# A change to a kernel

A Trainium2 kernel in raw Bass. Each change is traced through the code before it is run; then its result is given, and at the end why.

## The inputs

From the reference program:

~~~python
D_MODEL = 2048
BATCH = 1
SEQ = 256
DEPTH = 1
ATT_HEADS = 16
ATT_KV_HEADS = 2
ATT_HEAD_DIM = 64
ATT_WIDTH = ATT_HEADS * ATT_HEAD_DIM
ATT_KV_WIDTH = ATT_KV_HEADS * ATT_HEAD_DIM
WINDOW = 128
ATT_BLOCK = 128
ROPE_DIM = ATT_HEAD_DIM // 4
ROPE_THETA = 500000.0
M_HEADS = 4
M_QK_DIM = 128
M_V_DIM = 256
M_QK_WIDTH = M_HEADS * M_QK_DIM
M_WIDTH = M_HEADS * M_V_DIM
M_CHUNK = 64
CONV_WIDTH = 4
D_FF = 5632
NORM_EPS = 1e-6
NEG_INF = -1e30
N_MOD = 9
PROJ_SIZES = (ATT_WIDTH, ATT_KV_WIDTH, ATT_KV_WIDTH,
              2 * M_QK_WIDTH, M_WIDTH,
              M_HEADS, M_HEADS, M_WIDTH,
              2 * D_MODEL)
PROJ_OUT = sum(PROJ_SIZES)
kernel_name = "hybrid_swa_mlstm_macaron_adaln"
_drawn_inputs = setup_inputs
def setup_inputs(seed: int = 0) -> dict:
    key = jax.random.key(seed)
    ks = jax.random.split(key, 24)
    f32 = jnp.float32
    D = D_MODEL
    def nrm(k, shape, scale):
        return jax.random.normal(k, shape, f32) * scale
    x = nrm(ks[0], (BATCH, SEQ, D), 1.0)
    c = nrm(ks[1], (BATCH, D), 1.0)
    offset = jax.random.randint(ks[2], (BATCH, 1), 0, 4096, dtype=jnp.int32)
    positions = (offset + jnp.arange(SEQ, dtype=jnp.int32)[None, :]).astype(jnp.int32)
    return {
        'x': x,
        'c': c,
        'positions': positions,
        'w_ada': nrm(ks[3], (DEPTH, D, N_MOD * D), 0.5 * D ** -0.5),
        'b_ada': nrm(ks[4], (DEPTH, N_MOD * D), 0.02),
        'norm1_g': 1.0 + nrm(ks[5], (DEPTH, D), 0.02),
        'ffn1_w_in': nrm(ks[6], (DEPTH, D, 2 * D_FF), D ** -0.5),
        'ffn1_w_out': nrm(ks[7], (DEPTH, D_FF, D), D_FF ** -0.5),
        'norm2_g': 1.0 + nrm(ks[8], (DEPTH, D), 0.02),
        'w_in': nrm(ks[9], (DEPTH, D, PROJ_OUT), D ** -0.5),
        'conv_w': nrm(ks[10], (DEPTH, CONV_WIDTH, 2 * M_QK_WIDTH), CONV_WIDTH ** -0.5),
        'conv_b': nrm(ks[11], (DEPTH, 2 * M_QK_WIDTH), 0.02),
        'b_igate': nrm(ks[12], (DEPTH, M_HEADS), 0.1),
        'b_fgate': jnp.linspace(3.0, 6.0, M_HEADS, dtype=f32)[None, :] + nrm(ks[13], (DEPTH, M_HEADS), 0.1),
        'sinks': nrm(ks[14], (DEPTH, ATT_HEADS), 1.0),
        'mlstm_norm_g': 1.0 + nrm(ks[15], (DEPTH, M_WIDTH), 0.02),
        'w_att_up': nrm(ks[16], (DEPTH, ATT_WIDTH, D), ATT_WIDTH ** -0.5),
        'w_mlstm_up': nrm(ks[17], (DEPTH, M_WIDTH, D), M_WIDTH ** -0.5),
        'w_out': nrm(ks[18], (DEPTH, D, D), D ** -0.5),
        'norm3_g': 1.0 + nrm(ks[19], (DEPTH, D), 0.02),
        'ffn2_w_in': nrm(ks[20], (DEPTH, D, 2 * D_FF), D ** -0.5),
        'ffn2_w_out': nrm(ks[21], (DEPTH, D_FF, D), D_FF ** -0.5),
        'final_g': 1.0 + nrm(ks[22], (D,), 0.02),
    }
def setup_inputs(seed=0):
    import zlib
    import numpy as np
    out = dict(_drawn_inputs(seed))
    spreads = {}
    factors = {'b_ada': 3.692,
     'norm1_g': 8.0,
     'norm2_g': 8.0,
     'conv_b': 200.0,
     'b_igate': 200.0,
     'sinks': 64.0,
     'mlstm_norm_g': 173.365,
     'norm3_g': 24.266,
     'final_g': 22.374,
     'conv_w': 4.383}
    for name, (base, spread) in spreads.items():
        noise = np.random.default_rng([zlib.crc32(name.encode()), seed]).standard_normal(out[name].shape)
        drawn = base * np.exp(spread * noise) if base else spread * noise
        out[name] = __import__('jax').numpy.asarray(drawn.astype(out[name].dtype))
    for name, factor in factors.items():
        out[name] = (out[name] * factor).astype(out[name].dtype)
    return out
~~~

## The kernel

This version passes the check below. Parts that the changes do not touch are left out, as marked.

~~~python
from contextlib import ExitStack
import numpy as np
import concourse.bass as bass
from concourse import mybir
F32 = mybir.dt.float32
F32R = mybir.dt.float32r
I32 = mybir.dt.int32
ALU = mybir.AluOpType
ACT = mybir.ActivationFunctionType
AX = mybir.AxisListType
P = 128
NC = 512
RING = 4
ADA_RING = 4
ADA_W = 1024
EPS = 1e-6
NEG = -1e30
ROPE_THETA = 500000.0
WINDOW = 128
TWO_PI_A = 6.28125
TWO_PI_B = float(np.float32(np.floor((2 * np.pi - 6.28125) * 2 ** 20) / 2 ** 20))
TWO_PI_C = float(2 * np.pi - 6.28125 - TWO_PI_B)
ROUND_MAGIC = 12582912.0
class Phase:
    def __init__(self, n, per, c0, a0, b0, nat0):
        self.n, self.per, self.c0, self.a0, self.b0, self.nat0 = n, per, c0, a0, b0, nat0
def build(nc, x, c, positions, w_ada, b_ada, norm1_g, ffn1_w_in, ffn1_w_out, norm2_g, w_in,
          conv_w, conv_b, b_igate, b_fgate, sinks, mlstm_norm_g, w_att_up, w_mlstm_up, w_out,
          norm3_g, ffn2_w_in, ffn2_w_out, final_g, out):
    T, D = x.shape[1], x.shape[2]
    TT = T // P
    KD = D // P
    FF = ffn1_w_out.shape[1]
    HQ = sinks.shape[1]
    ATT = w_att_up.shape[1]
    HD = ATT // HQ
    MH = b_igate.shape[1]
    MW = w_mlstm_up.shape[1]
    MV = MW // MH
    MQK2 = conv_w.shape[2]
    DK = MQK2 // (2 * MH)
    CONV = conv_w.shape[1]
    KVW = (w_in.shape[2] - ATT - MQK2 - 2 * MW - 2 * MH - 2 * D) // 2
    KV = KVW // HD
    OK = ATT
    OV = OK + KVW
    OM = OV + KVW
    OMV = OM + MQK2
    OI = OMV + MW
    OF = OI + MH
    OO = OF + MH
    OG = OO + MW
    ROT = HD // 4
    HALF = ROT // 2
    assert TT == 2 and KD == 16 and DK == P and WINDOW == P and MV == 2 * P and KV == 2
    PARTS = (4, 4, 3)
    assert sum(PARTS) * NC == FF
    plan = {}
    total = [0, 0, 0, 0]
    def plan_phase(name, iters, chunks, a, b, nat=0):
        plan[name] = Phase(iters, chunks, *total)
        for k, more in enumerate((iters * chunks, a, b, nat)):
            total[k] += more
    def plan_ffn(f):
        for p, g in enumerate(PARTS):
            plan_phase(f"ffn{f}_in{p}", g, 8, g, 0, g)
            plan_phase(f"ffn{f}_out{p}", 4, 4, 2, 2)
    plan_ffn(1)
    plan_phase("proj", 4, 8, 4, 4)
    plan_phase("rest", 1, 4, 1, 0)
    plan_phase("gates", 4, 8, 4, 4)
    plan_phase("up", 4, 4, 4, 4, 4)
    plan_phase("wout", 4, 4, 2, 2)
    plan_ffn(2)
    REST_W = OG - 8 * NC
    ADA = {"start0": ("pair", 0), "start1": ("pair", 2), "ffn1_in0": ("pair", 4), "ffn1_out0": ("one", 6),
           "ffn1_in1": ("pair", 7), "ffn1_out1": ("one", 9), "ffn1_in2": ("late", 10), "ffn1_out2": ("one", 11),
           "proj": ("pair", 12), "up": ("one", 14), "wout": ("one", 15), "ffn2_in0": ("pair", 16)}
    ada_first = {}
    flush_at = []
    tiles_of = []
    t = 0
    for name, (kind, first) in ADA.items():
        ada_first[name] = t
        halves = 2 if kind == "pair" else 1
        t += halves * KD
        flush_at.append((first, halves))
        tiles_of.append(t)
    def flush_no(half_row):
        return next(k for k, (first, n) in enumerate(flush_at) if first <= half_row < first + n)
    def ada_tile(name, i, j):
        kind, first = ADA[name]
        if kind == "pair":
            return ada_first[name] + 8 * i + j, first + j % 2, 4 * i + j // 2
        if kind == "one":
            return ada_first[name] + 4 * i + j, first, 4 * i + j
        if isinstance(i, int) and i == 0:
            return None
        return ada_first[name] + 8 * (i - 1) + j, first, 8 * (i - 1) + j
    GROUPS_AT = {3: (0, 1, 2), 4: (3,), 5: (4,), 6: (5,), 7: (6, 7)}
    FIRST_AT = {0: (0, 1), 1: (2,), 2: (3,), 8: (4, 5), 9: (6,), 10: (7,)}
    FIRST_TILES = {5: range(4), 6: (4, 5), 7: (6, 7)}
    START1_TILES = {4: range(3), 5: range(3, 6), 6: range(6, 9), 7: range(9, 32)}
    FIRST_CHUNKS = (0, 1, 4, 5, 2, 3, 6, 7)
    ROW = (0, 2, 1, 3, *range(4, 18))
    SH1, SC1, GT1, SH2, SC2, GT2, SH3, SC3, GT3 = range(9)
    with ExitStack() as ctx:
        def sb(name, shape, dt=F32):
            return ctx.enter_context(nc.sbuf_tensor(name, shape, dt))
        def psum(name, shape):
            return ctx.enter_context(nc.psum_tensor(name, shape, F32))
        def sem(name):
            return ctx.enter_context(nc.semaphore(name))
        h = sb("h", [P, TT, D])
        with nc.sbuf_tensor("raw", [P, RING, 4, NC], F32) as raw:
            pass
        lo = sb("lo", [P, RING, 4, NC], F32R)
        hi = sb("hi", [P, RING, 2, NC], F32R)
        act_hi = sb("act_hi", [P, KD, T], F32R)
        act_lo = sb("act_lo", [P, KD, T], F32R)
        def shared(*groups):
            out = []
            for g in groups:
                with ExitStack() as inner:
                    out.append([inner.enter_context(nc.sbuf_tensor(*t)) for t in g])
            size = max(sum(int(np.prod(t[1][1:])) for t in g) for g in groups)
            sb("at_" + groups[0][0][0], [P, size])
            return out
        (ada_w,), (s_sb, p_t, q_st, q_t, k_g, mq_t, w_sb, a_t) = shared(
            [("ada_w", [P, ADA_RING, ADA_W], F32)],
            [("s_sb", [P, 2, 3 * P], F32), ("p_t", [P, 2, 3, P], F32), ("q_st", [P, TT, 2 * HD], F32),
             ("q_t", [HD, 2, T], F32), ("k_g", [HD, T], F32), ("mq_t", [P, 2, T], F32), ("w_sb", [P, 3 * P], F32),
             ("a_t", [P, 3, P], F32)])
        (ada_acc,), (r_row, dgm) = shared(
            [("ada_acc", [P, 2, ADA_W], F32)],
            [("r_row", [P, MH, T], F32), ("dgm", [P, TT, MH, P], F32)])
        (buf_a, buf_b), (k_t, xpad, rope_t), (par_in, bada_in) = shared(
            [("buf_a", [P, TT, NC], F32), ("buf_b", [P, TT, NC], F32)],
            [("k_t", [HD, KV, T], F32), ("xpad", [P, 2, CONV - 1 + T], F32),
             ("rope_t", [P, 4, (HQ + KV) * HALF], F32)],
            [("par_in", [P, P], F32), ("bada_in", [P, 2, P], F32)])
        ident = sb("ident", [P, P])
        ones = sb("ones", [P, P])
        tri = sb("tri", [P, P])
        mask = sb("mask", [P, 2 * P])
        dg = sb("dg", [P, TT, P])
        par = sb("par", [P, P])
        bada = sb("bada", [P, 9 * KD])
        cond = sb("cond", [P, KD])
# ... lines 150 to 160 left out
        with ExitStack() as inner:
            hid_hi = inner.enter_context(nc.sbuf_tensor("hid_hi", [P, KD, T], F32R))
            hid_lo = inner.enter_context(nc.sbuf_tensor("hid_lo", [P, KD, T], F32R))
            pad = inner.enter_context(nc.sbuf_tensor("pad", [P, 1024], F32))
            gt_row = inner.enter_context(nc.sbuf_tensor("gt_row", [P, D], F32))
            fin_row = inner.enter_context(nc.sbuf_tensor("fin_row", [P, D], F32))
# ... lines 167 to 260 left out
        PAR = {}
# ... lines 262 to 271 left out
        NPAR = sum(r[1] for r in par_rows)
        assert NPAR <= P
        bada_rows = b_ada.rearrange("a (k p) -> (a k) p", p=P)
        NB = 9 * KD
        x_tok = x.rearrange("a (t p) d -> (a p) t d", p=P)
        out_tok = out.rearrange("a (t p) d -> (a p) t d", p=P)
        wada = w_ada.rearrange("a (k p) n -> p (a k) n", p=P)
        w_ffn_in = {1: ffn1_w_in.rearrange("a (k p) n -> p (a k) n", p=P),
                    2: ffn2_w_in.rearrange("a (k p) n -> p (a k) n", p=P)}
        w_ffn_out = {1: ffn1_w_out.rearrange("a (k p) n -> p (a k) n", p=P),
                     2: ffn2_w_out.rearrange("a (k p) n -> p (a k) n", p=P)}
        w_in_k = w_in.rearrange("a (k p) n -> p (a k) n", p=P)
        w_att_k = w_att_up.rearrange("a (k p) n -> p (a k) n", p=P)
        w_m_k = w_mlstm_up.rearrange("a (k p) n -> p (a k) n", p=P)
        w_out_k = w_out.rearrange("a (k p) n -> p (a k) n", p=P)
        def over(eng, n, body):
            body(0, True)
            if n > 1:
                with eng.Fori(1, n) as i:
                    body(i, False)
        block = ctx.enter_context(nc.Block())
        @block.sync
        def _(sp):
            off = 0
            for src, n, row in par_rows:
                sp.dma_start(par_in[row:row + n, :], src).then_inc(params_in, 16)
            sp.dma_start(bada_in[:, 0, :], bada_rows[0:P, :]).then_inc(params_in, 16)
            sp.dma_start(bada_in[0:NB - P, 1, :], bada_rows[P:NB, :]).then_inc(params_in, 16)
            def load_ada(name, i, j):
                what = ada_tile(name, i, j)
                if what is None:
                    return
                tile, half_row, kt = what
                if not (isinstance(tile, int) and tile < ADA_RING):
                    sp.wait_ge(ada_done, tile - (ADA_RING - 1))
                sp.dma_start(ada_w[:, j % ADA_RING, :],
                             wada[:, bass.ds(kt, 1), ROW[half_row] * ADA_W:(ROW[half_row] + 1) * ADA_W])\
                    .then_inc(ada_in[j % ADA_RING], 16)
            def load(ph, i, j, src, kn, w=NC):
                cidx = ph.c0 + ph.per * i + j
                if not (isinstance(cidx, int) and cidx < RING):
                    sp.wait_ge(unit_used, 2 * (cidx - (RING - 1)))
                sp.dma_start(raw[:, j % RING, 0:kn, 0:w], src).then_inc(raw_in[j % RING], 16)
            def ffn_chunk(name, i, g, pos, j):
                src = w_ffn_in[int(name[3])][:, (j % 4) * 4:(j % 4) * 4 + 4, bass.ds(g * NC + (j // 4) * FF, NC)]
                load(plan[name], i, pos, src, 4)
            sp.dma_start(pos_i[:, :], positions.rearrange("a (t p) -> (a p) t", p=P),
                         allow_slow_non_contiguous=True).then_inc(rows_in, 16)
            sp.dma_start(sink_row[:, :], sinks.broadcast_to([P, HQ])).then_inc(rows_in, 16)
            sp.dma_start(gb_row[:, 0, :], b_igate.broadcast_to([P, MH])).then_inc(rows_in, 16)
            sp.dma_start(gb_row[:, 1, :], b_fgate.broadcast_to([P, MH])).then_inc(rows_in, 16)
            sp.dma_start(h[:, :, :], x_tok).then_inc(x_in, 16)
            ffn_chunk("ffn1_in0", 0, 0, 0, FIRST_CHUNKS[0])
            over(sp, 4, lambda i, first: [load_ada("start0", i, j) for j in range(8)])
            for pos in (1, 2, 3):
                ffn_chunk("ffn1_in0", 0, 0, pos, FIRST_CHUNKS[pos])
            over(sp, 4, lambda i, first: [load_ada("start1", i, j) for j in range(8)])
            def load_ffn(f):
                g0 = 0
                for p, ng in enumerate(PARTS):
                    name = f"ffn{f}_in{p}"
                    def ffn_in(i, first, name=name, g0=g0):
                        for j in range(8):
                            if first and name == "ffn1_in0":
                                if j >= 4:
                                    ffn_chunk(name, 0, 0, j, FIRST_CHUNKS[j])
                                    for tile in FIRST_TILES.get(j, ()):
                                        load_ada(name, 0, tile)
                                continue
                            ffn_chunk(name, i, i + g0, j, j)
                            if name in ADA:
                                load_ada(name, i, j)
                    over(sp, ng, ffn_in)
                    name = f"ffn{f}_out{p}"
                    def ffn_out(b, first, name=name, g0=g0, ng=ng):
                        for j in range(4):
                            src = w_ffn_out[f][:, g0 * 4 + j * ng:g0 * 4 + (j + 1) * ng, bass.ds(b * NC, NC)]
                            load(plan[name], b, j, src, ng)
                            if name in ADA:
                                load_ada(name, b, j)
                    over(sp, 4, ffn_out)
                    g0 += ng
            load_ffn(1)
            def proj_pair(name, col0):
                def body(i, first):
                    for j in range(8):
                        src = w_in_k[:, (j % 4) * 4:(j % 4) * 4 + 4,
                                     bass.ds(i * (2 * NC) + (col0 + (j // 4) * NC), NC)]
                        load(plan[name], i, j, src, 4)
                        if name in ADA:
                            load_ada(name, i, j)
                over(sp, 4, body)
            proj_pair("proj", 0)
            for j in range(4):
                load(plan["rest"], 0, j, w_in_k[:, j * 4:j * 4 + 4, 8 * NC:OG], 4, REST_W)
            proj_pair("gates", OG)
            def up(i, first):
                for j in range(4):
                    w = w_att_k if j < 2 else w_m_k
                    load(plan["up"], i, j, w[:, (j % 2) * 4:(j % 2) * 4 + 4, bass.ds(i * NC, NC)], 4)
                    if not first:
                        load_ada("up", i, j)
                if first:
                    sp.wait_ge(o_ok, HQ // 2)
                    sp.wait_ge(m_num, MH)
                    for j in range(4):
                        load_ada("up", i, j)
            over(sp, 4, up)
            def wout(i, first):
                for j in range(4):
                    load(plan["wout"], i, j, w_out_k[:, j * 4:j * 4 + 4, bass.ds(i * NC, NC)], 4)
                    load_ada("wout", i, j)
# ... lines 384 to 408 left out
        def m_cols(hd, qk):
            cs = OM + qk * (MQK2 // 2) + hd * DK
            return proj[:, :, cs:cs + DK]
        def units(chunks, kn):
            for j in range(chunks):
                for half in (0, 1):
                    n = min(2, kn - 2 * half)
                    yield j, half, j * kn + 2 * half, n
        @block.tensor
        def _(pe):
# ... lines 419 to 432 left out
            def transposes(nb):
                pe.wait_ge(nat_ok, nb + 1)
                for b in (0, 1):
                    for ft in (0, 1):
                        for tt in range(TT):
                            mm = pe.transpose(px[:, b, ft * T + tt * P:ft * T + (tt + 1) * P],
                                              buf_b[:, tt, (2 * b + ft) * P:(2 * b + ft + 1) * P], ident[:, :])
                    mm.then_inc(nat_tr, 1)
# ... lines 441 to 452 left out
            def gate_rows(n):
                pe.wait_ge(gt_diag, n + 1)
                for q in range(4):
                    if q >= 2:
                        pe.wait_ge(gt_ok, 4 * n + q - 1)
                    pe.matmul((pr, pm)[q % 2][:, :], ones[:, :], gt_row[:, q * NC:(q + 1) * NC],
                              start=True, stop=True).then_inc(gt_mm, 1)
# ... lines 460 to 504 left out
            def norm_group(n, g):
                if g == 0:
                    pe.wait_ge(diag_ok, n + 1)
                turn(g, (0, 8, 24)[n] + g, lambda tt, k: h[:, tt, k * P:(k + 1) * P], True)
            def first_body(ph):
                norm_group(0, 0)
                norm_group(0, 1)
                for n_ in range(16):
                    j, half = FIRST_CHUNKS[n_ // 2], n_ % 2
                    g = 2 * (j % 4) + half
                    if n_ == 8:
# ... lines 516 to 523 left out
            def ffn(f):
                for p, ng in enumerate(PARTS):
                    name = f"ffn{f}_in{p}"
                    ph = plan[name]
                    n = 0 if f == 1 else 2
                    if name == "ffn1_in1":
                        flush(6)
                    if name == "ffn1_in2":
                        flush(9)
                    if name == "ffn2_in0":
                        flush(15)
                    def body(i, first):
                        if first and name == "ffn1_in0":
                            first_body(ph)
                            return
                        in_body(ph, i, first, True, turn_group=(lambda g: norm_group(n, g)) if first and p == 0 else None,
                                g0=(0, 8, 24)[n])
                    over(pe, ng, body)
                    name = f"ffn{f}_out{p}"
                    done = {"ffn1_out0": 4, "ffn1_out1": 7, "ffn1_out2": 10, "ffn2_out0": 16}.get(name)
                    if done is not None:
                        flush(done)
                    out_phase(plan[name], ng, ph.nat0 + ng - 1, gate={"ffn1_out0": 0, "ffn2_out0": 2}.get(name))
            pe.wait_ge(consts, 2)
            pe.wait_ge(params_in, 16 * (len(par_rows) + 2))
# ... lines 549 to 599 left out
            def q_turn(n):
                pe.wait_ge(q_in, n + 1)
                for tt in range(TT):
                    mm = pe.transpose(px[:, 0, tt * P:(tt + 1) * P], q_st[:, tt, :], ident[:, :])
                mm.then_inc(q_mm, 1)
# ... lines 605 to 612 left out
            def p_turn(n):
                pe.wait_ge(p_ok, n + 1)
                for hh in (0, 1):
                    for b in range(3):
                        mm = pe.transpose(px[:, hh, b * P:(b + 1) * P], s_sb[:, hh, b * P:(b + 1) * P], ident[:, :])
                mm.then_inc(pt_mm, 1)
# ... lines 619 to 666 left out
            def out_group(g):
                if g == 4:
                    pe.wait_ge(m_out, MH)
                if g == 0:
                    pe.wait_ge(o_ok, HQ // 2)
                turn(g, 16 + g, lambda tt, k: proj[:, tt, k * P:(k + 1) * P] if k < 8
                     else proj[:, tt, OMV + (k - 8) * P:OMV + (k - 7) * P], False)
            def up(i, first):
                if first:
                    out_group(0)
                    out_group(1)
                for n_, (j, half, k0, n) in enumerate(units(4, 4)):
                    if n_ == 0:
                        pe.wait_ge(pa_free, ph.a0 + i)
                    if n_ == 4:
                        if not first:
                            transposes(ph.nat0 + i - 1)
                        pe.wait_ge(pb_free, ph.b0 + i)
                    if first:
                        pe.wait_ge(xt_lo, 16 + n_ + 1)
                    unit(ph, i, j, half, k0, n, act_hi, act_lo, pa if n_ < 4 else pb, n_ % 4 == 0, n_ % 4 == 3)
                    if first and n_ < 6:
                        out_group(n_ + 2)
# ... lines 690 to 694 left out
        def _(act):
            steps = [0]
            def link(ins):
                steps[0] += 1
                ins.then_inc(act_step, 1)
                act.wait_ge(act_step, steps[0])
            def split(ph, i, j, half, n, w=NC):
                u = 2 * (ph.c0 + ph.per * i + j) + half
                if half == 0:
                    act.wait_ge(raw_in[j % RING], 16 * (ph.c0 // RING + (ph.per // RING) * i + j // RING + 1))
                if not (isinstance(u, int) and u < 4):
                    act.wait_ge(unit_used, u - 3)
                act.copy(hi[:, (2 * j + half) % 4, 0:n, 0:w], raw[:, j % RING, 2 * half:2 * half + n, 0:w])\
                    .then_inc(hi_done, 1)
            def nat_evac_at(nb, slot):
                for b in (0, 1):
                    act.wait_ge(consts, 2)
                    act.wait_ge(nat_tr, 2 * nb + b + 1)
                    k = 4 * slot + 2 * b
                    act.copy(hid_hi[:, bass.ds(k, 2), :], px[:, b, :].rearrange("p (k t) -> p k t", k=2))\
                        .then_inc(nat_hi, 1)
# ... lines 716 to 720 left out
                    if n_ == 3 and not first and evac_b:
                        evac_b(i - 1)
                    if n_ == (15 if first and ph.c0 == 0 else 11):
                        evac_a(i)
                        if nat and not first:
                            nat_evac_at(ph.nat0 + i - 1, i - 1)
                    if step:
                        step(n_)
            def squares(h_blocks, b):
                act.wait_ge(h_ok, h_blocks)
                for tt in range(TT):
                    ins = act.activation(buf_b[:, tt, :], h[:, tt, b * NC:(b + 1) * NC], ACT.Square,
                                         accum_out=ss4[:, tt, b:b + 1])
                ins.then_inc(ss_ok, 1)
            def out_phase(ph, kn, nat_last, gate=None, scale=1.0, sq=None):
                for b in range(4):
                    for n_, (j, half, k0, n) in enumerate(units(4, kn)):
                        split(ph, b, j, half, n)
                        if b == 0 and n_ == 7:
                            nat_evac_at(nat_last, kn - 1)
                        if b == 1 and n_ == 3 and gate is not None:
                            for q in range(4):
                                act.wait_ge(gt_mm, 4 * gate + q + 1)
                                act.activation(gt_row[:, q * NC:(q + 1) * NC], (pr, pm)[q % 2][:, :],
                                               ACT.Copy, scale=scale).then_inc(gt_ok, 1)
                        if b > 0 and n_ == 5 and sq is not None:
                            squares(sq + b, b - 1)
            def turn_affine(g, count, scale, bias):
                act.wait_ge(xt_mm, count + 1)
                if count >= 2:
                    act.wait_ge(xt_lo, count - 1)
                if scale is None:
                    act.copy(buf_a[:, g % 2, :], px[:, g % 2, :]).then_inc(xt_f, 1)
                    return
                for k in (0, 1):
                    kt = 2 * g + k
                    ins = act.activation(buf_a[:, g % 2, k * T:(k + 1) * T], px[:, g % 2, k * T:(k + 1) * T],
                                         ACT.Identity, scale=scale(kt), bias=bias(kt))
                ins.then_inc(xt_f, 1)
            def root(n):
                act.wait_ge(rt_ok, 2 * n + 1)
                act.activation(st[:, 2, :], st[:, 1, :], ACT.Sqrt).then_inc(rt_ok, 1)
            def norm(n, h_blocks, sh, g0, n_):
                if n_ == (3 if n > 0 else 0):
                    if n > 0:
                        squares(h_blocks, 3)
                    root(n)
                    act.wait_ge(diag_ok, n + 1)
                for g in (FIRST_AT if n == 0 else GROUPS_AT).get(n_, ()):
                    if (n, g) == (0, 4):
                        act.wait_ge(gain_ok, 1)
                    turn_affine(g, g0 + g, lambda k: gain[:, k:k + 1], lambda k: mod[:, sh * KD + k:sh * KD + k + 1])
            def silu(k):
                def run(i):
                    first = isinstance(i, int) and k.nat0 + i == 0
                    act.wait_ge(unit_used, 2 * (k.c0 + k.per * i) + (12 if first else 8))
                    if not (isinstance(i, int) and k.nat0 + i == 0):
                        act.wait_ge(nat_ok, k.nat0 + i)
                    act.activation(buf_a[:, :, :], pa[:, :, :], ACT.Silu).then_inc(pa_free, 1)
                return run
            def ffn(f, mid):
                for p, ng in enumerate(PARTS):
                    ph = plan[f"ffn{f}_in{p}"]
                    over(act, ng, lambda i, first: in_body(ph, i, first, silu(ph), None, True,
                                                           mid=mid if p == 0 else None))
                    name = f"ffn{f}_out{p}"
                    out_phase(plan[name], ng, ph.nat0 + ng - 1,
                              gate={"ffn1_out0": 0, "ffn2_out0": 2}.get(name), scale=0.5,
                              sq=(8 if f == 1 else 24) if p == 2 else None)
            act.wait_ge(par_ok, 1)
            act.activation(cond[:, :], par[:, PAR["c"]:PAR["c"] + KD], ACT.Silu).then_inc(cond_ok, 1)
            act.wait_ge(rope_ang, 1)
            act.activation(ang[:, 6:8, :, :], ang[:, 4:6, :, :], ACT.Sin).then_inc(trig_ok, 1)
            act.wait_ge(x_in, 16)
            act.wait_ge(bada_ok, 1)
            for b in range(3):
                for tt in range(TT):
                    ins = act.activation(buf_b[:, tt, :], h[:, tt, b * NC:(b + 1) * NC], ACT.Square,
                                         accum_out=ss4[:, tt, b:b + 1])
                link(ins)
            for tt in range(TT):
                ins = act.activation(buf_b[:, tt, :], h[:, tt, 3 * NC:], ACT.Square, accum_out=ss4[:, tt, 3:4])
            ins.then_inc(ss_ok, 4)
            ffn(1, lambda n_: norm(0, None, SH1, 0, n_))
            def evac(ph, bank, free, after, dst, func, c0):
                def run(i):
                    act.wait_ge(consts, 2)
                    act.wait_ge(unit_used, 2 * (ph.c0 + ph.per * i) + after)
                    act.activation(dst[:, :, bass.ds(i * (2 * NC) + c0, NC)], bank[:, :, :], func)\
                        .then_inc(free, 1)
                return run
            ph = plan["proj"]
            copy_a = evac(ph, pa, pa_free, 8, proj, ACT.Copy, 0)
            copy_b = evac(ph, pb, pb_free, 16, proj, ACT.Copy, NC)
            def proj_step(n_):
                if n_ == 9:
                    act.wait_ge(kt_mm, 1)
                    act.copy(k_t[:, :, :], pr[0:HD, :].rearrange("p (g t) -> p g t", g=KV)).then_inc(kt_ok, 1)
                if n_ in (8, 10, 12, 14):
                    hd = (n_ - 8) // 2
                    act.wait_ge(m_tr, hd + 1)
                    if hd > 0:
                        act.wait_ge(m_conv, hd)
                    act.copy(xpad[:, :, CONV - 1:], px[:, hd % 2, :].rearrange("p (a t) -> p a t", a=2))\
                        .then_inc(m_pad, 1)
            over(act, 3, lambda i, first: in_body(ph, i, first, copy_a, copy_b, False,
                                                  mid=lambda n_: norm(1, 12, SH2, 8, n_)))
            in_body(ph, 3, False, copy_a, copy_b, False, step=proj_step)
            rp = plan["rest"]
            for n_, (j, half, k0, n) in enumerate(units(4, 4)):
                split(rp, 0, j, half, n, REST_W)
                if n_ == 1:
                    act.wait_ge(g_abs, 1)
                    link(act.activation(m_st[:, 10:12, :], m_st[:, 8:10, :], ACT.Exp, scale=-1.0))
                    act.activation(m_st[:, 8:10, :], m_st[:, 10:12, :], ACT.Ln, bias=1.0).then_inc(g_ln, 1)
                if n_ == 3:
                    copy_b(3)
                if n_ == 5:
                    act.wait_ge(m_conv, MH)
                    for hd in range(MH):
                        for qk in (0, 1):
                            cb = PAR["conv_b"] + qk * MH + hd
                            dst = m_cols(hd, qk)
                            ins = act.activation(dst, dst, ACT.Silu, bias=par[:, cb:cb + 1])
                    ins.then_inc(m_qk, 1)
            act.wait_ge(g_row, 1)
            act.copy(r_row[:, :, 0:P], pr[:, :].rearrange("p (a t) -> p a t", a=MH))
            act.copy(r_row[:, :, P:T], pm[:, :].rearrange("p (a t) -> p a t", a=MH)).then_inc(g_rowok, 1)
            gp = plan["gates"]
            def rest_evac(n_):
                if n_ != 3:
                    return
                act.wait_ge(unit_used, 2 * rp.c0 + 8)
                act.copy(proj[:, :, 8 * NC:OG], pa[:, :, 0:REST_W]).then_inc(pa_free, 1)
            def pair_in(n):
                act.wait_ge(rope_ok, 1)
                if not (isinstance(n, int) and n == 0):
                    act.wait_ge(q_mm, n)
                act.copy(q_st[:, :, :], proj[:, :, bass.ds(n * (2 * HD), 2 * HD)]).then_inc(q_in, 1)
            def pair_q(n, g):
                act.wait_ge(q_mm, n + 1)
                act.copy(q_t[:, 0, :], px[0:HD, 0, 0:T])
                act.copy(k_g[:, :], k_t[:, g, :])
                act.copy(q_t[:, 1, :], px[HD:2 * HD, 0, 0:T]).then_inc(q_ok, 1)
            def pair_exp(n):
                act.wait_ge(mx_ok, n + 1)
                act.activation(m_st[:, 6, :], m_st[:, 5, :], ACT.Exp)
                for hh in (0, 1):
                    for b, cols in ((0, slice(0, P)), (1, slice(P, 3 * P))):
                        o = 2 * b + hh
                        ins = act.activation(s_sb[:, hh, cols], s_sb[:, hh, cols], ACT.Exp,
                                             bias=m_st[:, 4, o:o + 1], accum_out=m_st[:, 7, o:o + 1])
                ins.then_inc(p_ok, 1)
            def pair_pt(n):
                act.wait_ge(pt_mm, n + 1)
                act.copy(p_t[:, :, :, :], px[:, :, 0:3 * P].rearrange("p a (b t) -> p a b t", b=3))\
                    .then_inc(pt_ok, 1)
            def heads_step(i, n_):
                if n_ == 0:
                    pair_in(2 * i)
                    act.wait_ge(m_qk, 1)
                    for qk in (0, 1):
                        src = proj[:, :, bass.ds(i * DK + (OM + qk * (MQK2 // 2)), DK)]
                        ins = act.copy(mq_t[:, qk, :].rearrange("p (t c) -> p t c", t=TT), src)
                    ins.then_inc(m_q, 1)
                if n_ == 3:
                    pair_q(2 * i, i // 2)
                if n_ == 4:
                    act.wait_ge(m_max, i + 1)
                    act.activation(w_sb[:, 0:P], w_sb[:, 0:P], ACT.Exp, bias=m_st[:, 12, 0:1])
                    act.activation(w_sb[:, P:3 * P], w_sb[:, P:3 * P], ACT.Exp, bias=m_st[:, 12, 1:2])
                    act.activation(m_st[:, 13, 0:2], m_st[:, 13, 2:4], ACT.Exp).then_inc(m_w, 1)
                if n_ == 5:
                    pair_in(2 * i + 1)
                if n_ == 6:
                    pair_exp(2 * i)
                if n_ == 7:
                    act.wait_ge(m_at, i + 1)
                    act.copy(a_t[:, :, :], pr[:, 0:3 * P].rearrange("p (b t) -> p b t", b=3)).then_inc(m_atok, 1)
                if n_ == 8:
                    pair_pt(2 * i)
                if n_ == 10:
                    pair_q(2 * i + 1, i // 2)
                if n_ == 12:
                    act.wait_ge(m_h, i + 1)
                    for tt in range(TT):
                        ins = act.activation((w_sb, s_sb[:, 0, :])[tt][:, 0:MV], proj[:, tt, bass.ds(i * MV + OMV, MV)],
                                             ACT.Square, accum_out=h_sq[:, 0, tt, bass.ds(i, 1)])
                    ins.then_inc(m_ss, 1)
                if n_ == 14:
                    pair_exp(2 * i + 1)
                if n_ == 15:
                    pair_pt(2 * i + 1)
            graw_a = evac(gp, pa, pa_free, 8, gates, ACT.Copy, 0)
            graw_b = evac(gp, pb, pb_free, 16, gates, ACT.Copy, NC)
            over(act, 4, lambda i, first: in_body(gp, i, first, graw_a, graw_b, False, mid=rest_evac,
                                                  step=lambda n_: heads_step(i, n_)))
            ph = plan["up"]
            def m_group(g):
                turn_affine(g, 16 + g, lambda k: par[:, PAR["mg"] + k - 8:PAR["mg"] + k - 7], lambda k: 0.0)
            def up(i, first):
                for n_, (j, half, k0, n) in enumerate(units(4, 4)):
                    split(ph, i, j, half, n)
                    if first and n_ == 1:
                        act.wait_ge(m_var, 1)
                        act.activation(h_sq[:, 2, :, :], h_sq[:, 1, :, :], ACT.Sqrt).then_inc(m_rt, 1)
                        act.activation(proj[:, :, OO:OG], proj[:, :, OO:OG], ACT.Sigmoid).then_inc(proj_ok, 1)
                    if first:
                        for g in GROUPS_AT.get(n_, ()):
                            if g < 4:
                                turn_affine(g, 16 + g, None, None)
                            else:
                                m_group(g)
                    if first and n_ == 3:
                        graw_b(3)
                    if n_ == (7 if first else 3):
                        if first:
                            act.wait_ge(pa_free, gp.a0 + 4)
                            act.wait_ge(pb_free, gp.b0 + 4)
                        for c0 in (0, D):
                            g_ = gates[:, :, bass.ds(i * NC + c0, NC)]
                            act.activation(g_, g_, ACT.Sigmoid).then_inc(gate_sig, 1)
                if not first:
                    nat_evac_at(ph.nat0 + i - 1, i - 1)
            over(act, 4, up)
            out_phase(plan["wout"], 4, ph.nat0 + 3, gate=1, sq=12)
            ffn(2, lambda n_: norm(2, 16, SH3, 24, n_))
            squares(28, 3)
            root(3)
        @block.vector
        def _(dve):
            steps = [0]
            def link(ins):
                steps[0] += 1
                ins.then_inc(dve_step, 1)
                dve.wait_ge(dve_step, steps[0])
            def split(ph, i, j, half, n, w=NC):
                u = 2 * (ph.c0 + ph.per * i + j) + half
                dve.wait_ge(hi_done, u + 1)
                s = slice(2 * half, 2 * half + n)
                dve.tensor_tensor(lo[:, j % RING, s, 0:w], raw[:, j % RING, s, 0:w],
                                  hi[:, (2 * j + half) % 4, 0:n, 0:w].bitcast(F32), ALU.subtract)\
                    .then_inc(lo_done, 1)
            def ada(name, i, j):
                what = ada_tile(name, i, j)
                kind = ADA[name][0]
                if what is None:
                    if j == 0:
                        dve.wait_ge(flushed, flush_no(ADA[name][1] - 2) + 1)
                        dve.memset(ada_acc[:, ADA[name][1] % 2, :], 0.0).then_inc(ada_zero, 1)
                    return
                tile, half_row, kt = what
                dve.wait_ge(ada_in[j % ADA_RING], 16 * ada_use(name, i, j))
                wt = ada_w[:, j % ADA_RING, :]
                acc = ada_acc[:, half_row % 2, :]
                if isinstance(kt, int) and kt == 0:
                    if half_row > 1:
                        dve.wait_ge(flushed, flush_no(half_row - 2) + 1)
                    dve.tensor_scalar(acc, wt, cond[:, 0:1], None, ALU.mult).then_inc(ada_done, 1)
                    return
                dve.wait_ge(ada_done, tile - 1 if kind == "pair" else tile)
                if kind == "late":
                    dve.wait_ge(ada_zero, 1)
                dve.scalar_tensor_tensor(out=acc, in0=wt, scalar=cond[:, bass.ds(kt, 1)], in1=acc,
                                         op0=ALU.mult, op1=ALU.add).then_inc(ada_done, 1)
            def ada_use(name, i, j):
                tiles = 4 if ADA[name][0] == "one" else 8
                it = i - 1 if ADA[name][0] == "late" else i
                return ada_first[name] // ADA_RING + (tiles // ADA_RING) * it + j // ADA_RING + 1
# ... lines 990 to 998 left out
            def nat_evac(nb, slot):
                for b in (0, 1):
                    dve.wait_ge(nat_hi, 2 * nb + b + 1)
                    k = 4 * slot + 2 * b
                    dve.tensor_tensor(hid_lo[:, bass.ds(k, 2), :], px[:, b, :].rearrange("p (k t) -> p k t", k=2),
                                      hid_hi[:, bass.ds(k, 2), :].bitcast(F32), ALU.subtract).then_inc(nat_lo, 1)
            def hidden(ph, i):
                dve.wait_ge(unit_used, 2 * (ph.c0 + ph.per * (i + 1)))
                dve.wait_ge(pa_free, ph.a0 + i + 1)
                dve.tensor_tensor(buf_b[:, :, :], buf_a[:, :, :], pb[:, :, :], ALU.mult)\
                    .then_inc(nat_ok, 1)
            def ffn_in(name, ng, mid):
                ph = plan[name]
                def body(i, first):
                    for n_, (j, half, k0, n) in enumerate(units(8, 4)):
# ... lines 1014 to 1020 left out
                        if half == 1 and name in ADA:
                            if first and name == "ffn1_in0":
                                for tile in FIRST_TILES.get(j, ()):
                                    ada(name, 0, tile)
                            else:
# ... lines 1026 to 1061 left out
            def rstd(n):
                dve.wait_ge(ss_ok, 4 * n + 4)
                link(dve.tensor_reduce(st[:, 0, :], ss4[:, :, :], AX.X, ALU.add))
                dve.tensor_scalar(st[:, 1, :], st[:, 0, :], 1.0 / D, EPS, ALU.mult, ALU.add).then_inc(rt_ok, 1)
                dve.wait_ge(rt_ok, 2 * n + 2)
                link(dve.reciprocal(st[:, 3, :], st[:, 2, :]))
                newton(st[:, 3, :], st[:, 1, :], st[:, 4, :], st[:, 5, :], st[:, 6, :])
            def newton(r, v, t0, t1, res):
                link(dve.tensor_tensor(t0, r, r, ALU.mult))
                link(dve.tensor_tensor(t1, t0, v, ALU.mult))
                link(dve.tensor_scalar(t1, t1, -0.5, 1.5, ALU.mult, ALU.add))
                link(dve.tensor_tensor(res, r, t1, ALU.mult))
            def turn_split(groups, count0):
                for g in groups:
                    dve.wait_ge(xt_f, count0 + g + 1)
                    src = buf_a[:, g % 2, :].rearrange("p (k t) -> p k t", k=2)
                    ks = slice(2 * g, 2 * g + 2)
                    dve.tensor_copy(act_hi[:, ks, :], src).then_inc(xt_hi, 1)
                    dve.wait_ge(xt_hi, count0 + g + 1)
                    dve.tensor_tensor(act_lo[:, ks, :], src, act_hi[:, ks, :].bitcast(F32), ALU.subtract)\
                        .then_inc(xt_lo, 1)
            def diagonals(n):
                rstd(n)
                for tt in range(TT):
                    dve.tensor_scalar(dg[:, tt, :], ident[:, :], st[:, 6, tt:tt + 1], None, ALU.mult)
# ... lines 1087 to 1094 left out
            def norm(n, sc, g, g0, n_):
                if n_ == 3:
                    diagonals(n)
                    dve.wait_ge(mod_ok, flush_no(2 * sc + 1) + 1)
                    gains(sc, g, 0, KD, diag_ok)
                turn_split(GROUPS_AT.get(n_, ()), g0)
            def ffn(f, mid, out0):
                for p, ng in enumerate(PARTS):
                    name = f"ffn{f}_in{p}"
                    ph = plan[name]
                    ffn_in(name, ng, mid)
                    oname = f"ffn{f}_out{p}"
                    tail = out_phase(oname, ng, ph.nat0 + ng - 1, lambda: hidden_last(ph, ng - 1),
                                    out0 + p, 0 if f == 1 else 2,
                                    flush_m={"ffn1_out0": (4,), "ffn1_out1": (6, 7)[1:], "ffn1_out2": (10,),
                                             "ffn2_out0": (16,)}.get(oname, ()),
                                    diag_m={"ffn1_out0": GT1, "ffn2_out0": GT3}.get(oname))
                    nxt = {"ffn1_out0": 6, "ffn1_out1": 9}.get(oname)
                    mid = at_3(tail, nxt)
                return tail
            def at_3(tail, half_row):
                def run(n_):
                    if n_ == 3:
                        tail()
                        if half_row is not None:
                            mod_row(half_row)
                return run
# ... lines 1122 to 1140 left out
            def hidden_last(ph, i):
                hidden(ph, i)
# ... lines 1143 to 1153 left out
            def first_norm(n_):
                if n_ == 0:
                    mod_row(0)
                    gains(SC1, "g1", 0, KD // 2, diag_ok)
                turn_split(FIRST_AT.get(n_, ()) if n_ < 8 else (), 0)
                for tile in START1_TILES.get(n_, ()):
                    ada("start1", tile // 8, tile % 8)
                if n_ == 7:
                    mod_row(2)
                    gains(SC1, "g1", KD // 2, KD, gain_ok)
                turn_split(FIRST_AT.get(n_, ()) if n_ >= 8 else (), 0)
            tail = ffn(1, first_norm, 0)
            def mid2(n_):
                if n_ == 3:
                    tail()
                    mod_row(11)
                norm(1, SC2, "g2", 8, n_)
            ph = plan["proj"]
            def rope():
# ... lines 1173 to 1175 left out
                HR = HQ + KV
# ... lines 1177 to 1214 left out
            def proj_step(n_):
                if n_ == 4:
                    rope()
                if n_ in (9, 11, 13, 15):
                    conv((n_ - 9) // 2)
# ... lines 1220 to 1251 left out
            def chain(i, ins):
                count[0] += 1
                ins.then_inc(dve_step, 1)
                dve.wait_ge(dve_step, heads_base + i * HEAD_LINKS + count[0])
# ... lines 1256 to 1271 left out
            def soft_b(i, n):
                dve.wait_ge(p_ok, n + 1)
                chain(i, dve.tensor_tensor(m_st[:, 7, :], m_st[:, 7, :], m_st[:, 6, :], ALU.add))
                chain(i, dve.reciprocal(m_st[:, 8, :], m_st[:, 7, :]))
# ... lines 1276 to 1332 left out
            HEAD_LINKS = 17
            def gates_body(i, first):
                count[0] = 0
                for n_, (j, half, k0, n) in enumerate(units(8, 4)):
                    split(gp, i, j, half, n)
                    heads_step(i, n_)
                assert count[0] == HEAD_LINKS, count[0]
            over(dve, 4, gates_body)
            steps[0] = heads_base + 4 * HEAD_LINKS
            def head_norms():
                dve.wait_ge(m_ss, MH)
                dve.tensor_scalar(h_sq[:, 1, :, :], h_sq[:, 0, :, :], 1.0 / MV, EPS, ALU.mult, ALU.add)\
                    .then_inc(m_var, 1)
                dve.wait_ge(m_rt, 1)
                dve.wait_ge(m_var, 1)
                v, y = h_sq[:, 1, :, :], h_sq[:, 2, :, :]
                t0, t1, res = (m_st[:, k:k + 2, :] for k in (0, 2, 4))
                link(dve.reciprocal(res, y))
                newton(res, v, t0, t1, h_sq[:, 3, :, :])
                dve.wait_ge(proj_ok, 1)
                for hd in range(MH):
                    for tt in range(TT):
                        vs = slice(OMV + hd * MV, OMV + (hd + 1) * MV)
                        os = slice(OO + hd * MV, OO + (hd + 1) * MV)
                        ins = dve.scalar_tensor_tensor(out=proj[:, tt, vs], in0=proj[:, tt, vs],
                                                       scalar=h_sq[:, 3, tt, hd:hd + 1], in1=proj[:, tt, os],
                                                       op0=ALU.mult, op1=ALU.mult)
                    ins.then_inc(m_out, 1)
            ph = plan["up"]
            def mix_a(i):
                dve.wait_ge(unit_used, 2 * (ph.c0 + ph.per * i) + 4)
                dve.wait_ge(gate_sig, 2 * i + 1)
                dve.wait_ge(xt_lo, 24)
                dve.tensor_tensor(buf_a[:, :, :], pa[:, :, :], gates[:, :, bass.ds(i * NC, NC)], ALU.mult)\
                    .then_inc(pa_free, 1)
            def mix_b(i):
                dve.wait_ge(unit_used, 2 * (ph.c0 + ph.per * i) + 8)
                dve.wait_ge(gate_sig, 2 * i + 2)
                dve.tensor_tensor(buf_b[:, :, :], pb[:, :, :], gates[:, :, bass.ds(i * NC + D, NC)], ALU.mult)\
                    .then_inc(pb_free, 1)
                dve.wait_ge(pb_free, ph.b0 + i + 1)
                dve.wait_ge(pa_free, ph.a0 + i + 1)
                dve.tensor_tensor(buf_b[:, :, :], buf_b[:, :, :], buf_a[:, :, :], ALU.add).then_inc(nat_ok, 1)
            def up(i, first):
                for n_, (j, half, k0, n) in enumerate(units(4, 4)):
                    split(ph, i, j, half, n)
                    if n_ == 3:
                        if not first:
                            mix_b(i - 1)
                    if first and n_ == 1:
                        head_norms()
                    if first:
                        turn_split(GROUPS_AT.get(n_, ()), 16)
                    if half == 1 and not first:
                        ada("up", i, j)
                mix_a(i)
                if first:
                    for j in range(4):
                        ada("up", i, j)
                if not first:
                    nat_evac(ph.nat0 + i - 1, i - 1)
            over(dve, 4, up)
            tail2 = out_phase("wout", 4, ph.nat0 + 3, lambda: mix_b(3), 3, 1, flush_m=(14,), diag_m=GT2)
            def mid3(n_):
                if n_ == 3:
                    tail2()
                    mod_row(15)
                norm(2, SC3, "g3", 24, n_)
            ffn(2, mid3, 4)()
            rstd(3)
            dve.wait_ge(fin_in, 16)
            for q in range(4):
                cols = slice((q % 2) * (D // 2), (q % 2 + 1) * (D // 2))
                dve.scalar_tensor_tensor(out=h[:, q // 2, cols], in0=h[:, q // 2, cols],
                                         scalar=st[:, 6, q // 2:q // 2 + 1], in1=fin_row[:, cols],
                                         op0=ALU.mult, op1=ALU.mult).then_inc(fin_ok, 1)
_INS = ['x', 'c', 'positions', 'w_ada', 'b_ada', 'norm1_g', 'ffn1_w_in', 'ffn1_w_out', 'norm2_g', 'w_in',
        'conv_w', 'conv_b', 'b_igate', 'b_fgate', 'sinks', 'mlstm_norm_g', 'w_att_up', 'w_mlstm_up',
        'w_out', 'norm3_g', 'ffn2_w_in', 'ffn2_w_out', 'final_g']
def kernel(**inputs):
    import numpy as _np
    import concourse.bacc as _bacc
    from concourse import mybir as _mybir
    from concourse.bass_utils import run_bass_kernel_spmd as _run
    nc = _bacc.Bacc("TRN2", target_bir_lowering=False, num_devices=1)
    arrays, args = {}, []
    for name in _INS:
        a = _np.ascontiguousarray(inputs[name])
        arrays[f"in_{name}_dram"] = a
        args.append(nc.dram_tensor(f"in_{name}_dram", a.shape, _mybir.dt.from_np(a.dtype), kind="ExternalInput").ap())
    shape = inputs["x"].shape
    args.append(nc.dram_tensor("out_0_dram", shape, _mybir.dt.float32, kind="ExternalOutput").ap())
    build(nc, *args)
    r = _run(nc, [arrays], core_ids=[0])
    return r.results[0]["out_0_dram"]
~~~

## The check

Each version is built for the chip and then run in the instruction-level simulator with its race detector on. The run must end, and the outputs must be finite and agree with the reference within bounds. A version can fail by a data race, a semaphore race, a deadlock, NaN or inf, wrong values, a read of memory that it has not written, or a refusal by the build. The simulator fills memory that was never written with NaN and refuses most reads of bytes that still belong to an earlier tile.

## Change 1, to the kernel above

~~~diff
--- before.py
+++ after.py
@@ -100,7 +100,9 @@
     GROUPS_AT = {3: (0, 1, 2), 4: (3,), 5: (4,), 6: (5,), 7: (6, 7)}
     FIRST_AT = {0: (0, 1), 1: (2,), 2: (3,), 8: (4, 5), 9: (6,), 10: (7,)}
     FIRST_TILES = {5: range(4), 6: (4, 5), 7: (6, 7)}
-    START1_TILES = {4: range(3), 5: range(3, 6), 6: range(6, 9), 7: range(9, 32)}
+    START1_TILES = {0: range(2), 1: range(2, 5), 2: range(5, 8), 3: range(8, 10), 4: range(10, 13),
+                    5: range(13, 16), 6: range(16, 19), 7: range(19, 32)}
+    OUT_AT = {1: (0, 1), 3: (2,), 4: (3,), 5: (4,), 6: (5,), 7: (6, 7)}
     FIRST_CHUNKS = (0, 1, 4, 5, 2, 3, 6, 7)
     ROW = (0, 2, 1, 3, *range(4, 18))
     SH1, SC1, GT1, SH2, SC2, GT2, SH3, SC3, GT3 = range(9)
@@ -321,9 +323,8 @@
             sp.dma_start(gb_row[:, 0, :], b_igate.broadcast_to([P, MH])).then_inc(rows_in, 16)
             sp.dma_start(gb_row[:, 1, :], b_fgate.broadcast_to([P, MH])).then_inc(rows_in, 16)
             sp.dma_start(h[:, :, :], x_tok).then_inc(x_in, 16)
-            ffn_chunk("ffn1_in0", 0, 0, 0, FIRST_CHUNKS[0])
             over(sp, 4, lambda i, first: [load_ada("start0", i, j) for j in range(8)])
-            for pos in (1, 2, 3):
+            for pos in range(4):
                 ffn_chunk("ffn1_in0", 0, 0, pos, FIRST_CHUNKS[pos])
             over(sp, 4, lambda i, first: [load_ada("start1", i, j) for j in range(8)])
             def load_ffn(f):
@@ -764,7 +765,7 @@
                 if n_ == (3 if n > 0 else 0):
                     if n > 0:
                         squares(h_blocks, 3)
-                    root(n)
+                        root(n)
                     act.wait_ge(diag_ok, n + 1)
                 for g in (FIRST_AT if n == 0 else GROUPS_AT).get(n_, ()):
                     if (n, g) == (0, 4):
@@ -801,6 +802,7 @@
             for tt in range(TT):
                 ins = act.activation(buf_b[:, tt, :], h[:, tt, 3 * NC:], ACT.Square, accum_out=ss4[:, tt, 3:4])
             ins.then_inc(ss_ok, 4)
+            root(0)
             ffn(1, lambda n_: norm(0, None, SH1, 0, n_))
             def evac(ph, bank, free, after, dst, func, c0):
                 def run(i):
@@ -848,7 +850,7 @@
             act.copy(r_row[:, :, P:T], pm[:, :].rearrange("p (a t) -> p a t", a=MH)).then_inc(g_rowok, 1)
             gp = plan["gates"]
             def rest_evac(n_):
-                if n_ != 3:
+                if n_ != 1:
                     return
                 act.wait_ge(unit_used, 2 * rp.c0 + 8)
                 act.copy(proj[:, :, 8 * NC:OG], pa[:, :, 0:REST_W]).then_inc(pa_free, 1)
@@ -921,19 +923,19 @@
             def up(i, first):
                 for n_, (j, half, k0, n) in enumerate(units(4, 4)):
                     split(ph, i, j, half, n)
-                    if first and n_ == 1:
+                    if first and n_ == 2:
                         act.wait_ge(m_var, 1)
                         act.activation(h_sq[:, 2, :, :], h_sq[:, 1, :, :], ACT.Sqrt).then_inc(m_rt, 1)
                         act.activation(proj[:, :, OO:OG], proj[:, :, OO:OG], ACT.Sigmoid).then_inc(proj_ok, 1)
                     if first:
-                        for g in GROUPS_AT.get(n_, ()):
+                        for g in OUT_AT.get(n_, ()):
                             if g < 4:
                                 turn_affine(g, 16 + g, None, None)
                             else:
                                 m_group(g)
                     if first and n_ == 3:
                         graw_b(3)
-                    if n_ == (7 if first else 3):
+                    if n_ == (5 if first else 3):
                         if first:
                             act.wait_ge(pa_free, gp.a0 + 4)
                             act.wait_ge(pb_free, gp.b0 + 4)
@@ -1379,10 +1381,10 @@
                     if n_ == 3:
                         if not first:
                             mix_b(i - 1)
-                    if first and n_ == 1:
+                    if first and n_ == 2:
                         head_norms()
                     if first:
-                        turn_split(GROUPS_AT.get(n_, ()), 16)
+                        turn_split(OUT_AT.get(n_, ()), 16)
                     if half == 1 and not first:
                         ada("up", i, j)
                 mix_a(i)
~~~

### Trace

1. Hunks in order.
- `START1_TILES` is spread over n_ 0..7 (was 4..7). It touches DVE order, `ada_acc`, `ada_w`, `ada_done`. A new dict `OUT_AT` is added.
- SP: raw chunk 0 of `ffn1_in0` is loaded after the `start0` tiles. Touches `raw`, `raw_in`.
- ACT `norm`: `root(n)` moves under `n > 0`, and `root(0)` is called before `ffn(1, ...)`. Touches `rt_ok`, `st[:, 2, :]`.
- `rest_evac` fires at n_ 1, not 3. Touches `pa`, `proj[:, :, 8*NC:OG]`, `pa_free`.
- ACT `up`: head-norm Sqrt/Sigmoid goes from n_ 1 to 2, the groups follow `OUT_AT`, and the first gate Sigmoid goes from n_ 7 to 5.
- DVE `up`: `head_norms` goes from n_ 1 to 2, and `turn_split` follows `OUT_AT`.

2. Coverage of `START1_TILES`: 0-1, 2-4, 5-7, 8-9, 10-12, 13-15, 16-18, 19-31. These are 32 tiles, each once and in order. The call is `ada("start1", tile // 8, tile % 8)`, so tile 0 is i=0, j=0: ada tile 32, half_row 2, kt 0, slot 0. Tile 31 is i=3, j=7: ada tile 63, half_row 3, kt 15. The DVE order of tiles is unchanged, so `ada_done, tile - 1` keeps its meaning.

3. Does tile 32 overwrite `ada_acc[:, 0, :]` before the `start0` rows are flushed? The kt==0 arm runs `dve.wait_ge(flushed, flush_no(half_row - 2) + 1)`, that is `flushed` >= 1 for half rows 2 and 3. That wait travels with the tile to n_ 0. Closed by that line; the flush body is left out.

4. Can the earlier tiles stall the start? SP issues `start0`, then raw positions 0..3 (cidx < RING, no wait), then `start1` tile t with `ada_done >= 32 + t - 3`. At n_ 0 DVE wants tiles 32 and 33, whose SP waits are 29 and 30, met inside `start0`. The last, 63, waits for 60, which is `start1` tile 28 inside DVE's n_ 7. Chunk position 4 lies behind all of them on SP, but n_ 0..7 need only positions 0..3. `mod_row(2)` stays after `range(19, 32)` at n_ 7. No cycle arises.

5. Raw chunk 0 later: does anything in `start0` need it? DVE's `start0` tiles need `ada_in` and, at kt > 0, `ada_done`. ACT's first `split` waits `raw_in[0]` >= 16, still the first increment on that semaphore. `raw_in` order per slot is unchanged.

6. `root(0)` ahead of `ffn(1)`: `act.wait_ge(rt_ok, 1)` needs DVE's `rstd(0)`, which waits `ss_ok` >= 4. The instruction just before is `ins.then_inc(ss_ok, 4)`. Could DVE need a `hi_done` before `rstd(0)`? `first_norm` at n_ 0 goes straight to `mod_row(0)` and `gains`, so the dg diagonals come in the left-out lines ahead of `ffn(1, first_norm, 0)`; no printed DVE split precedes them. ACT formerly ran only split 0 in between, whose sole output is `hi_done`. The second `rt_ok` increment still comes from ACT, and `wait_ge(diag_ok, n + 1)` stays at n_ 0 before the affine. For n = 1, 2 `root(n)` remains.

7. `rest_evac` at n_ 1. Does it deadlock or take `pa` early? It waits `unit_used >= 2 * rp.c0 + 8`. With gp.c0 = rp.c0 + 4 that equals 2*gp.c0: every rest unit. The inputs of those units come from ACT's rest splits, which are already issued, and from DVE's. Between old and new place ACT only ran splits 2 and 3, waiting for 7 and 8 rest units, so nothing that the rest units need was dropped. `in_body` is left out, but `heads_step` has no n_ 1 or 2 entry on ACT.

8. Bytes of that copy: OG = 4360, so columns 4096..4359, the tail of the output gate (OO = 3336). `pair_in(0)` reads columns 0..127, and the q/k copies read 1280..2303. The first reader is the Sigmoid of `up`, later on ACT. PE may start gates only at `pa_free >= gp.a0`, so `unit_used` waits in gates carry its completion back to ACT. No overlap.

9. `up`, first trip, ACT by hand (c0 = up's first chunk).
- n_ 0, 1: splits wait 2c0-3, 2c0-2. Then groups 0, 1 wait `xt_mm` 17, 18 and `xt_lo` 15, 16 (16 came from norm 1).
- n_ 2: split 2, then `m_var`.
- n_ 3: split 3 (2c0), group 2 (`xt_mm` 19, `xt_lo` 17), `graw_b(3)`.
- n_ 4: split 4 (unit 0), group 3.
- n_ 5: split 5, group 4 (`xt_mm` 21), Sigmoid of gates.
- n_ 6, 7: groups 5, then 6 and 7.

10. PE: `out_group(0)`, `out_group(1)` precede the loop and need `o_ok` >= 8. ACT's last contribution to attention is `pair_pt` at gates n_ 15, and neither ACT nor DVE has attention work in `up`, so the earlier wait at n_ 1 is not circular on the printed lines. After unit n_, `out_group(n_ + 2)` follows. Group 2 follows unit 0 (needs `xt_lo` 17, from DVE n_ 1). Group 3 follows unit 1 (18, also n_ 1). Group 4 follows unit 2 (19, DVE n_ 3) and waits `m_out`.

11. `m_out`: DVE at n_ 2 does split 2 (ACT split 2 precedes `m_var`), increments `m_var`, waits `m_rt` and `proj_ok`, both given by ACT at n_ 2. It needs nothing from PE's units. Unit 3 needs 20 (DVE n_ 4, after ACT n_ 4, after unit 1). Unit 4 needs `pb_free` from `graw_b(3)` at ACT n_ 3 and `xt_lo` 21. Unit 5 needs 22 before group 7. ACT's and DVE's group lists agree at every n_, so the chain ends.

12. Does `turn_split` at n_ 1 overwrite `act_hi[:, 0:4, :]` while gates units still read it? Formerly ACT had waited `unit_used` 2c0 at n_ 3; now only 2c0-2 at n_ 1. DVE's write follows `xt_f` 17, which follows `xt_mm` 17, on a PE transpose issued after all gates units. The Trainium skill states that PE MATMULs start and complete in program order, with updates attached to an engine instruction firing on completion. The ordering holds through `xt_mm`.

13. `buf_a` shares bytes with `k_t`, `xpad`, `rope_t`. The last `k_t` read is `pair_q(7)`, before `q_ok`, hence before `o_ok` 8 and `xt_mm` 17. The others are used before gates. Slot reuse in `buf_a` and `px` keeps `xt_lo >= count - 1`.

14. Gate Sigmoid at n_ 5, i = 0: columns 0..511 (`graw_a(0)`) and 2048..2559 (`graw_a(2)`). `pa_free >= gp.a0 + 4` and `pb_free >= gp.b0 + 4` are met, the last by `graw_b(3)` at n_ 3, two steps earlier. `mix_a` still waits `gate_sig`. `head_norms` scratch in `m_st[:, 0:6]` is only used later than before.

15. Forecast: every moved piece keeps its waits, and both sides of `OUT_AT` match. The riskiest new access is DVE's early write of `act_hi` groups 0 and 1, closed by `xt_f`/`xt_mm` behind PE order. The remaining doubt lies in the left-out `turn`, `in_body` and `flush`. A pass is expected.

Verdict before the run: it passes the check (chance of passing: 88 in 100).

### Result

The version passed the check.

## Why change 1 passed

A near version deadlocked:

~~~text
DeadlockException: Deadlock detected!
simulate(): machine quiescent with 52 timeline(s) still parked — deadlock:
  core 0 I-10404: parked on SemWait { wait: SyncWait { sync_type: semaphore, id: 104, ant_name: Some("raw_in0"), wait_mode: sem_ge_imm, wait_value: Some(16), wait_reg: None }, receive_overhead_ns: 8 }
  core 0 I-13247: parked on SemWait { wait: SyncWait { sync_type: semaphore, id: 135, ant_name: Some("rt_ok"), wait_mode: sem_ge_imm, wait_value: Some(2), wait_reg: None }, receive_overhead_ns: 7 }
[cut]
~~~

From that version to this one:

~~~diff
--- before.py
+++ after.py
@@ -766,5 +766,5 @@
                     if n > 0:
                         squares(h_blocks, 3)
-                    root(n)
+                        root(n)
                     act.wait_ge(diag_ok, n + 1)
                 for g in (FIRST_AT if n == 0 else GROUPS_AT).get(n_, ()):
@@ -803,4 +803,5 @@
                 ins = act.activation(buf_b[:, tt, :], h[:, tt, 3 * NC:], ACT.Square, accum_out=ss4[:, tt, 3:4])
             ins.then_inc(ss_ok, 4)
+            root(0)
             ffn(1, lambda n_: norm(0, None, SH1, 0, n_))
             def evac(ph, bank, free, after, dst, func, c0):
~~~

The place that could most easily have broken is the start. The change moves raw chunk 0 on SP behind all 32 `start0` tiles. ACT's first `split` waits `raw_in[0]` for 16, so ACT is held until SP has issued those tiles. SP's load of tile 31 waits `ada_done` >= 28, which only DVE supplies.

DVE needs ACT in between. `rstd(0)` waits `rt_ok` >= 2, and the second increment is the Sqrt in `root(0)`. What keeps the version right is `root(0)` placed directly after `ins.then_inc(ss_ok, 4)` and before `ffn(1, ...)`. ACT gives that increment before any wait on raw data.

The near version left `root(n)` inside `norm`, which ACT meets at n_ 0 after split 0. Its message shows `raw_in0` parked at 16, which is likely ACT's split 0, and `rt_ok` parked at 2, which is DVE's `rstd(0)`. SP's part in the cycle, likely an `ada_done` wait, is cut from the message, and the DVE lines that would show where `rstd(0)` stands among the `start0` tiles are left out; the deadlock implies that it stands ahead of at least the last tiles that SP waits for.

Before the change the same late `root(0)` was safe, because chunk 0 was loaded ahead of `start0`. The deciding rule comes from the code and the message: a queue stops at its first unmet wait, so the increment must stand ahead of it.

On a chip. No chip run of this version is shown, and a pass in the simulator leaves that open.

The trace in hindsight. The forecast was right, but by an incomplete reason. Step 6 comes closest: it follows `rt_ok` from `ss_ok` to `rstd(0)`. It names split 0's output only, not its wait on `raw_in[0]`, and step 5 lists needs of the `start0` tiles without the `rt_ok` wait on DVE's queue. The two hunks were never tied together.

Step 4 is false at "`start1` tile 28": `ada_done` 60 is 32 + 28 increments, so counted from 0 as in step 2 the last is tile 27. Step 13 is false at `rope_t`: with the tensors of a group laid one after another, `k_t` takes 512 words per partition and `xpad` 518, so `rope_t` begins past the 1024 words of `buf_a`, and shares bytes with `buf_b` only. Step 6 rested on left-out DVE lines for the place of the diagonals, step 7 on `in_body`, step 10 on the attention parts. The pass settles the doubts about `flush`, `turn` and `in_body` for the simulator only.

To carry over. When a load is moved behind others on its issuing queue, find every engine that waits for that load and check that no increment which the loads in front depend on stands after that wait in the engine's program.
